# A change to a kernel

A Trainium2 kernel in raw Bass. Each change is traced through the code before it is run; then its result is given, and at the end why.

## The inputs

From the reference program:

~~~python
D_MODEL = 1024
BATCH = 1
SEQ = 512
DEPTH = 2
PLE_DIM = 256
HEAD_DIM = 64
CHUNK = 128
A_HEADS = 4
A_WIDTH = A_HEADS * HEAD_DIM
B_HEADS = 6
B_WIDTH = B_HEADS * HEAD_DIM
RET_THETA = 10000.0
C_HEADS = 6
C_KV_HEADS = 2
C_GROUP = C_HEADS // C_KV_HEADS
C_WIDTH = C_HEADS * HEAD_DIM
C_KV_WIDTH = C_KV_HEADS * HEAD_DIM
WINDOW = 128
ROPE_THETA = 500000.0
ROPE_DIM = HEAD_DIM // 4
MIX_WIDTH = A_WIDTH + B_WIDTH + C_WIDTH
IN_SIZES = (A_WIDTH, A_WIDTH, B_WIDTH, B_WIDTH, B_WIDTH, B_WIDTH, C_WIDTH, C_KV_WIDTH, C_KV_WIDTH)
IN_WIDTH = 2 * A_WIDTH + 4 * B_WIDTH + C_WIDTH + 2 * C_KV_WIDTH
D_FF = ((8 * D_MODEL + 3 * 256 - 1) // (3 * 256)) * 256
EPS = 1e-6
NEG_INF = -1e30
kernel_name = 'hymba_style_gmlp_retention_swa_hybrid'
_drawn_inputs = setup_inputs
def setup_inputs(seed: int = 0) -> dict:
    key = jax.random.key(seed)
    ks = jax.random.split(key, 19)
    f32 = jnp.float32
    def nrm(k, shape, scale):
        return jax.random.normal(k, shape, f32) * scale
    def gain(k, shape):
        return 1.0 + 0.1 * jax.random.normal(k, shape, f32)
    return {
        'x': nrm(ks[0], (BATCH, SEQ, D_MODEL), 1.0),
        'p': nrm(ks[1], (DEPTH, BATCH, SEQ, PLE_DIM), 1.0),
        'norm_mix_pre': gain(ks[2], (DEPTH, D_MODEL)),
        'w_in': nrm(ks[3], (DEPTH, D_MODEL, IN_WIDTH), D_MODEL ** -0.5),
        'gmlp_ln_w': gain(ks[4], (DEPTH, A_WIDTH)),
        'gmlp_ln_b': nrm(ks[5], (DEPTH, A_WIDTH), 0.02),
        'gmlp_ws': nrm(ks[6], (DEPTH, A_HEADS, CHUNK, CHUNK), CHUNK ** -0.5),
        'gmlp_bs': 1.0 + nrm(ks[7], (DEPTH, A_HEADS, CHUNK), 0.1),
        'ret_gn_w': gain(ks[8], (DEPTH, B_WIDTH)),
        'attn_sinks': nrm(ks[9], (DEPTH, C_HEADS), 0.5),
        'w_out': nrm(ks[10], (DEPTH, MIX_WIDTH, D_MODEL), MIX_WIDTH ** -0.5),
        'norm_mix_post': gain(ks[11], (DEPTH, D_MODEL)),
        'norm_ffn_pre': gain(ks[12], (DEPTH, D_MODEL)),
        'w_ffn_in': nrm(ks[13], (DEPTH, D_MODEL, 2 * D_FF), D_MODEL ** -0.5),
        'w_ffn_out': nrm(ks[14], (DEPTH, D_FF, D_MODEL), D_FF ** -0.5),
        'norm_ffn_post': gain(ks[15], (DEPTH, D_MODEL)),
        'w_ple_gate': nrm(ks[16], (DEPTH, D_MODEL, D_MODEL), D_MODEL ** -0.5),
        'w_ple_proj': nrm(ks[17], (DEPTH, PLE_DIM, D_MODEL), PLE_DIM ** -0.5),
        'ple_norm': gain(ks[18], (DEPTH, D_MODEL)),
    }
def setup_inputs(seed=0):
    import zlib
    import numpy as np
    out = dict(_drawn_inputs(seed))
    spreads = {}
    factors = {'gmlp_ln_b': 6.022, 'attn_sinks': 3.251}
    for name, (base, spread) in spreads.items():
        noise = np.random.default_rng([zlib.crc32(name.encode()), seed]).standard_normal(out[name].shape)
        drawn = base * np.exp(spread * noise) if base else spread * noise
        out[name] = jnp.asarray(drawn.astype(out[name].dtype))
    for name, factor in factors.items():
        out[name] = (out[name] * factor).astype(out[name].dtype)
    return out
~~~

## The kernel

This version passes the check below. Parts that the changes do not touch are left out, as marked.

~~~python
import numpy as np
import concourse.bass as bass
from concourse import mybir
F32 = mybir.dt.float32
F32R = mybir.dt.float32r
BF16 = mybir.dt.bfloat16
I32 = mybir.dt.int32
ALU = mybir.AluOpType
ACT = mybir.ActivationFunctionType
AX = mybir.AxisListType
P = 128
D = 1024
S = 512
TILES = S // P
KD = D // P
HD = 64
A_HEADS = 4
B_HEADS = 6
C_HEADS = 6
BW = B_HEADS * HD
AW = A_HEADS * HD
FF = 2816
FCH = FF // P
PLE = 256
EPS = 1e-6
NEG = -1e30
SLOTS = 3
RAWS = 3
PIECE = 1024
GROUPS = {
    "ckv": (2 * AW + 5 * BW, 256),
    "cq": (2 * AW + 4 * BW, BW),
    "bk": (2 * AW + BW, BW),
    "bq": (2 * AW, BW),
    "bv": (2 * AW + 2 * BW, BW),
    "a": (0, 2 * AW),
    "bg": (2 * AW + 3 * BW, BW),
}
GNAMES = list(GROUPS)
def plan_strips():
    strips = []
    for g, (_, width) in GROUPS.items():
        n = 1 if width == 256 else 2
        strips += [("in", g, i) for i in range(n)]
    strips += [("out", None, i) for i in (3, 2, 1, 0)]
    strips += [("ffn", None, j) for j in range(FCH)]
    strips += [("fo", None, i) for i in range(FCH // 2)]
    strips += [("ple", None, 0)]
    strips += [("gate", None, i) for i in range(4)]
    return strips
STRIPS = plan_strips()
NS = len(STRIPS)
SIDX = {s: i for i, s in enumerate(STRIPS)}
def plan_mixers():
    at = {}
    def put(u, *e):
        at.setdefault(u, []).append(e)
    for c in range(TILES):
        put(9 + c, "swa_T", c)
        u = (13, 18, 24, 29)[c]
        for step, name in ((0, "swa_cur"), (1, "swa_prev"), (4, "swa_PT"), (6, "swa_o"), (9, "swa_yT")):
            put(u + step, name, c)
        u = 34 + 4 * c
        for step, name in ((0, "ret_T"), (2, "ret_sc"), (3, "ret_o")):
            put(u + step, name, c)
        put(41 + c, "gmlp_v", c)
        put(42 + c, "gmlp_n", c)
    for c in range(TILES):
        put(48 + c, "ret_norm", c)
        put(50 + c, "ret_yT", c)
    return at
def plan_schedule(depth):
    ev = []
    strips = {kind: [s for s in STRIPS if s[0] == kind] for kind, _, _ in STRIPS}
    ins, o, f, fo, g = (strips[kind] for kind in ("in", "out", "ffn", "fo", "gate"))
    ple = ("ple", None, 0)
    layer = 0
    def add(*e, lay=None):
        ev.append((layer if lay is None else lay, e))
    def mm(strip, m, lay=None):
        add("mm", strip, m, lay=lay)
    def close(strip):
        add("conv", SIDX[strip] + SLOTS)
    def tail(pair, renew, after):
        lay = layer + (after == "mix")
        for m in range(TILES):
            mm(pair[0], m)
            if m >= 1:
                add(*renew, m - 1)
            if m >= 2 and after != "mix":
                add("T", after, m - 2, lay=lay)
            if m >= 1 and after == "ffn":
                add("pre", after, m - 1, lay=lay)
            if m == TILES - 1:
                close(pair[0])
            mm(pair[1], m)
            if m >= 1 and after == "mix" and lay < depth:
                add("T", after, m - 1, lay=lay)
                if m < TILES - 1:
                    add("pre", after, m - 1, lay=lay)
    for m, stage in ((0, "T"), (0, "conv"), (0, "pre")):
        add("conv", 0) if stage == "conv" else add(stage, "mix", m)
    for layer in range(depth):
        if layer == 0:
            mm(ins[0], 0)
            add("T", "mix", 1)
            add("pre", "mix", 1)
            add("conv", 1)
            mm(ins[0], 1)
            add("T", "mix", 2)
            add("pre", "mix", 2)
            mm(ins[0], 2)
            add("conv", 2)
            add("T", "mix", 3)
            add("pre", "mix", 3)
            mm(ins[1], 0)
            mm(ins[1], 1)
            mm(ins[0], 3)
            close(ins[0])
        at = plan_mixers()
        u = 4
        for s in ins[1:]:
            for m in range(TILES):
                if u >= 6:
                    mm(s, m)
                for e in at.pop(u, ()):
                    add(*e)
                u += 1
            close(s)
        mm(o[0], 0)
        for e in at.pop(52):
            add(*e)
        mm(o[1], 0)
        for e in at.pop(53):
            add(*e)
        add("gmlp_mix")
        mm(o[0], 1)
        mm(o[1], 1)
        add("gmlp_yT")
        mm(o[0], 2)
        mm(o[1], 2)
        assert not at, at
        mm(o[0], 3)
        close(o[0])
        mm(o[1], 3)
        close(o[1])
        tail(o[2:], ("post", "mix"), "ffn")
        add("post", "mix", 3)
        close(o[3])
        mm(f[0], 0)
        add("T", "ffn", 2)
        add("pre", "ffn", 3)
        mm(f[1], 0)
        add("T", "ffn", 3)
        mm(f[2], 0)
        for j in range(3):
            mm(f[j], 1)
            close(f[j])
            add("mid", j)
        for j in range(3, FCH):
            mm(f[j], None)
            close(f[j])
            add("mid", j)
        for s in fo[:-2]:
            for m in (2, 3, 0, 1):
                mm(s, m)
            close(s)
        tail(fo[-2:], ("post", "ffn"), "gate")
        add("post", "ffn", 3)
        mm(ple, 0)
        add("T", "gate", 2)
        close(fo[-1])
        mm(ple, 1)
        add("T", "gate", 3)
        add("post", "ple", 0)
        mm(ple, 2)
        add("post", "ple", 1)
        mm(ple, 3)
        close(ple)
        add("post", "ple", 2)
        add("post", "ple", 3)
        for s in g[:2]:
            for m in range(TILES):
                mm(s, m)
            close(s)
        tail(g[2:], ("gated",), "mix")
        nxt = layer + 1
        if nxt < depth:
            add("gated", 3)
            mm(ins[0], 0, nxt)
            close(g[3])
            mm(ins[0], 1, nxt)
            add("T", "mix", 3, lay=nxt)
            add("pre", "mix", 2, lay=nxt)
            add("pre", "mix", 3, lay=nxt)
            mm(ins[0], 2, nxt)
            mm(ins[1], 0, nxt)
            mm(ins[1], 1, nxt)
            mm(ins[0], 3, nxt)
            add("conv", SIDX[ins[0]] + SLOTS, lay=nxt)
        else:
            add("gated", 3)
    return ev
ACT_EVAC = ["ckv", "cq", "bv", "a", "bg"]
DVE_EVAC = ["bk", "bq"]
POSTS = ["mix", "ffn", "ple"]
TSTAGES = ["mix", "ffn", "gate"]
def small_tables():
    f = np.float32
    pos = np.arange(S, dtype=f)
    def angles(half, theta):
        inv = (1.0 / (f(theta) ** (np.arange(half, dtype=f) / f(half)))).astype(f)
        a = (pos[:, None] * inv[None, :]).astype(f).reshape(TILES, P, half).transpose(1, 0, 2)
        return np.cos(a).astype(f).reshape(P, -1), np.sin(a).astype(f).reshape(P, -1)
    rc, rs = angles(HD // 2, 10000.0)
    sc, ss = angles(HD // 8, 500000.0)
    i = np.arange(P)
    lower_t = (i[:, None] <= i[None, :]).astype(f)
    upper_t = (i[:, None] > i[None, :]).astype(f)
    later = (i[None, :] > i[:, None]).astype(np.int32)
    g = np.log(1.0 - 2.0 ** (-5.0 - np.arange(B_HEADS, dtype=np.float64)))
    qs = np.exp((i[:, None] + 1.0) * g[None, :])
    ks = np.exp(-(i[:, None] + 1.0) * g[None, :]) * HD ** -0.5
    gc = np.exp(P * g)
    gcol = np.stack([np.where(i < HD, gc[2 * j], gc[2 * j + 1]) for j in range(3)], 1)
    table = np.concatenate([np.eye(P), rc, rs, sc, ss, lower_t, upper_t, qs, ks, gcol], 1)
    return np.ascontiguousarray(table.astype(f)), later
TABLE_COLS = {}
_at = 0
for _n, _w in (("ident", P), ("rcos", 128), ("rsin", 128), ("scos", 32), ("ssin", 32), ("lowT", P),
               ("upT", P), ("qs", 6), ("ks", 6), ("gcol", 3)):
    TABLE_COLS[_n] = (_at, _at + _w)
    _at += _w
TABLE_W = _at
def build_trunk(nc, depth, x_in, p_t, pre_mix, w_in, ln_w, ln_b, ws_t, bs_t, gn_w, sinks, w_out,
                post_mix, pre_ffn, w_ffn_in, w_ffn_out, post_ffn, w_gate, w_ple, ple_norm,
                table, later, out):
    KB = 1024
    BASE = (nc.sbuf_base + 31) // 32 * 32
    def place(name, shape, dt, kb):
        return nc.alloc_sbuf_tensor_at(name, shape, dt, offset=BASE + int(kb * KB))
    x = place("x", [P, TILES, D], F32, 0)
    h_hi = place("h_hi", [P, KD, S], F32R, 16)
    h_lo = place("h_lo", [P, KD, S], F32R, 32)
    mid_hi = place("mid_hi", [P, FCH, S], F32R, 48)
    mid_lo = place("mid_lo", [P, FCH, S], F32R, 92)
    raw = [place(f"raw{i}", [P, PIECE], F32, 136 + 4 * i) for i in range(RAWS)]
    w_hi = [place(f"w_hi{i}", [P, 2 * PIECE], F32R, 148 + 8 * i) for i in range(SLOTS)]
    w_lo = [place(f"w_lo{i}", [P, 2 * PIECE], F32R, 172 + 8 * i) for i in range(SLOTS)]
    post_w = place("post_w", [P, D], F32, 196)
    mix_col = place("mix_col", [P, KD], F32, 204.21875)
    tab = place("tab", [P, TABLE_W], F32, 200)
    later_m = place("later_m", [P, P], I32, 202.84375)
    tiny = place("tiny", [P, 216], F32, 203.34375)
    gnw = place("gnw", [P, BW], F32, 204.25)
    lnw = place("lnw", [P, AW], F32, 205.75)
    lnb = place("lnb", [P, AW], F32, 206.75)
    silu_g = place("silu_g", [P, S], F32, 205.75)
    y_hi = place("y_hi", [P, KD, S], F32R, 48)
    y_lo = place("y_lo", [P, KD, S], F32R, 64)
    bg = place("bg", [P, TILES, BW], F32, 80)
    bv = place("bv", [P, TILES, BW], F32, 86)
    bk = place("bk", [P, TILES, BW], F32, 92)
    bq = place("bq", [P, TILES, BW], F32, 98)
    kqT = place("kqT", [P, 2, 3, P], F32, 104)
    scm = place("scm", [P, 2, 3, P], F32, 107)
    prob = [place(f"prob{i}", [P, C_HEADS, P], F32, (110, 48)[i]) for i in range(2)]
    ptl = [place(f"ptl{i}", [P, C_HEADS, P], F32, (113, 64)[i]) for i in range(2)]
    ptu = [place(f"ptu{i}", [P, C_HEADS, P], F32, (116, 54)[i]) for i in range(2)]
    swa_y = [place(f"swa_y{i}", [P, C_HEADS, HD], F32, (110, 48)[i]) for i in range(2)]
    cq = [place(f"cq{i}", [P, BW], F32, 113 + 1.5 * i) for i in range(2)]
    ck = place("ck", [P, TILES, P], F32, 116)
    rope_x = place("rope_x", [P, BW], F32, 119)
    rope_a = place("rope_a", [P, BW], F32, 120.5)
    rope_b = place("rope_b", [P, BW], F32, 122)
    ret_oc = bq
    ret_y = bk
    ret_sq = place("ret_sq", [P, BW], F32, 120.5)
    cT = place("cT", [P, 4, S], F32, 123.5)
    uv = place("uv", [P, TILES, 2 * AW], F32, 123.5)
    cv = place("cv", [P, TILES, P], F32, 131.5)
    wsT = place("wsT", [P, A_HEADS, P], F32, 133.5)
    vn = place("vn", [P, TILES, AW], F32, 110)
    vsq = place("vsq", [P, AW], F32, 115)
    state = place("state", [P, 3, P], F32, 196)
    upd = place("upd", [P, D], F32, 92)
    xn = [place(f"xn{i}", [P, D], F32, 96 + 4 * i) for i in range(2)]
    junk = place("junk", [P, D], BF16, 104)
    pre_w = place("pre_w", [P, D], F32, 106)
    ple_n = place("ple_n", [P, TILES, D], F32, 48)
    ple_w = place("ple_w", [P, D], F32, 64)
    p_raw = place("p_raw", [P, 2, S], F32, 68)
    p_hi = place("p_hi", [P, 2, S], F32R, 72)
    p_lo = place("p_lo", [P, 2, S], F32R, 76)
    sig = place("sig", [P, D], F32, 80)
    def T_(name):
        a, b = TABLE_COLS[name]
        return tab[:, a:b]
    tiny_at = [0]
    def small(n):
        a = tiny_at[0]
        tiny_at[0] += n
        return tiny[:, a:a + n]
    bs = small(A_HEADS)
    snk = small(C_HEADS)
    ss_post = [small(2) for _ in range(2)]
    r_post = [small(1) for _ in range(2)]
    ss_pre = [small(1) for _ in range(2)]
    t_pre = small(1)
    t_post = small(1)
    r_pre = [small(1) for _ in range(2)]
    r_mix = [small(1) for _ in range(TILES)]
    nsnk = small(C_HEADS)
    half_neg = small(6)
# ... lines 315 to 329 left out
    banks = [nc.alloc_psum_tensor(f"bank{i}", [P, 512], F32) for i in range(8)]
    sems = {}
    def sem(name):
        sems[name] = nc.alloc_semaphore(name)
        return sems[name]
# ... lines 335 to 415 left out
    def y_count(layer, e):
        return len(order_yT) - order_yT[::-1].index((layer, e))
    order_T = [(layer, *e[1:]) for layer, e in schedule if e[0] == "T"]
    def t_count(layer, stage, m, half=1):
        return 2 * order_T.index((layer, stage, m)) + half + 1
    order_post = [(layer, *e[1:]) for layer, e in schedule if e[0] == "post"]
    def post_count(layer, stage, m):
        return order_post.index((layer, stage, m)) + 1
    def post_used(n):
        layer, stage, m = order_post[n - 1]
        if stage == "ple":
            return ple_ready, layer * TILES + m + 1
        return x_new, x_count(layer, stage, m)
    def x_count(layer, stage, m):
        return layer * 3 * TILES + TSTAGES.index(stage) * TILES + m + 1
    def pre_count(layer, stage, m):
        return layer * 2 * TILES + (TILES if stage == "ffn" else 0) + m + 1
    def xn_count(layer, m):
        return layer * TILES + m + 1
    def mm_count(layer, strip, m):
        return order_mm[(layer, strip, m)] + 1
    def used_count(g):
        return last_use[g] + 1
    def group_final(gname):
        n = 1 if GROUPS[gname][1] == 256 else 2
        return ("in", gname, n - 1)
    def evac(layer, gname, m):
        if gname in ACT_EVAC:
            return evac_act, layer * 4 * len(ACT_EVAC) + 4 * ACT_EVAC.index(gname) + m + 1
        return evac_dve, layer * 4 * len(DVE_EVAC) + 4 * DVE_EVAC.index(gname) + m + 1
    def pieces(g):
        layer, (kind, name, i) = g // NS, STRIPS[g % NS]
        def view(w, k0, kn, c0, cn):
            return w[layer, k0 * P:(k0 + kn) * P, c0:c0 + cn].rearrange("(k p) c -> p k c", p=P)
        if kind == "in":
            c0, width = GROUPS[name]
            kn = KD // (1 if width == 256 else 2)
            return [view(w_in, i * kn + j * kn // 2, kn // 2, c0, width) for j in range(2)]
        if kind == "ffn":
            return [view(w_ffn_in, 0, KD, j * FF + i * P, P) for j in range(2)]
        w = {"out": w_out, "fo": w_ffn_out, "gate": w_gate, "ple": w_ple}[kind]
        return [view(w, 2 * i + j, 1, 0, D) for j in range(2)]
    def piece_size(g):
        kind, name, _ = STRIPS[g % NS]
        return GROUPS[name][1] * (4 if GROUPS[name][1] == 256 else 2) if kind == "in" else PIECE
    def in_parts(g, j):
        kind, name, i = STRIPS[g % NS]
        n = piece_size(g)
        if kind != "in":
            return [(slice(0, n), None)]
        width = GROUPS[name][1]
        kn = n // width
        k0 = (i * 2 + j) * kn
        return [(slice(k * width, (k + 1) * width), k0 + k) for k in range(kn)]
    def swa_bank(c, g):
        return banks[4 + 2 * (c % 2) + g]
    def ret_y_bank(c):
        return banks[7] if c < TILES - 1 else banks[5]
    with nc.Block() as block:
        @block.sync
        def _(sp):
            def load_x(m):
                sp.dma_start(x[:, m, :], x_in[m * P:(m + 1) * P, :]).then_inc(x_loaded[m], 16)
# ... lines 479 to 481 left out
            for g in range(depth * NS):
# ... lines 483 to 497 left out
                if s == SIDX[("ffn", None, 6)]:
                    sp.wait_ge(x_new, x_count(layer, "mix", 3))
                    sp.dma_start(post_w[:], post_ffn[layer:layer + 1, :].partition_broadcast(P)).then_inc(post_w_loaded, 16)
                if s == SIDX[("ple", None, 0)]:
# ... lines 502 to 525 left out
        def _(pe):
            def mm3(out_ap, a_hi, a_lo, b_hi, b_lo, start, stop):
                pe.matmul(out_ap, a_hi, b_hi, start=start, stop=False, skip_group_check=True)
                pe.matmul(out_ap, a_hi, b_lo, start=False, stop=False, skip_group_check=True)
                return pe.matmul(out_ap, a_lo, b_hi, start=False, stop=stop, skip_group_check=True)
            def ts(m):
                return slice(m * P, (m + 1) * P)
            def mm_in(layer, g, strip, m):
# ... lines 534 to 537 left out
                if i == 0:
# ... lines 539 to 541 left out
                    else:
                        pe.wait_ge(h_lo_ready, t_count(layer, "mix", m))
                hi = w_hi[g % SLOTS][:, 0:kn * width].rearrange("p (k c) -> p k c", k=kn)
                lo = w_lo[g % SLOTS][:, 0:kn * width].rearrange("p (k c) -> p k c", k=kn)
# ... lines 546 to 552 left out
            def mm_rows(a_hi, a_lo, k0, g, m, first, final):
                for k in range(2):
                    for half in range(2):
                        c = slice(k * D + half * 512, k * D + half * 512 + 512)
                        last = mm3(banks[2 * m + half][:, :], a_hi[:, k0 + k, ts(m)], a_lo[:, k0 + k, ts(m)],
                                   w_hi[g % SLOTS][:, c], w_lo[g % SLOTS][:, c],
                                   first and k == 0, final and k == 1)
                return last
            def mm_ffn(layer, g, strip, m):
                j = strip[2]
                cols = slice(0, S) if m is None else slice(m * S // 2, (m + 1) * S // 2)
                for part in range(2):
                    for k in range(KD):
                        c = slice(part * PIECE + k * P, part * PIECE + (k + 1) * P)
                        last = mm3(banks[2 * (j % 4) + part][:, cols], w_hi[g % SLOTS][:, c],
                                   w_lo[g % SLOTS][:, c], h_hi[:, k, cols], h_lo[:, k, cols],
                                   k == 0, k == KD - 1)
                return last
# ... lines 571 to 612 left out
            def transposes(layer, stage, m):
                src = x[:, m, :]
                if stage == "gate":
                    pe.wait_ge(x_new, x_count(layer, "ffn", m))
                elif stage == "mix" and layer == 0:
                    pe.wait_ge(x_loaded[m], 16)
                elif stage == "mix":
                    pe.wait_ge(x_new, x_count(layer - 1, "gate", m))
                else:
# ... lines 622 to 630 left out
            def rows(g):
                return slice(HD * g, HD * (g + 1))
# ... lines 633 to 768 left out
        def _(act):
            def y_split(layer, e, bank, dst):
                n = y_count(layer, e)
                act.wait_ge(y_T, n)
                act.activation(dst, bank, ACT.Copy).then_inc(y_hi_ready, 1)
            def conv(g):
                if g >= depth * NS:
                    return
# ... lines 777 to 790 left out
            def after_squares():
                if squares[0]:
                    act.wait_ge(pre_sq, squares[0])
                if squares[1]:
                    act.wait_ge(post_sq, squares[1])
            def pre(layer, stage, m):
                n = pre_count(layer, stage, m)
                if layer == 0 and stage == "mix":
                    act.wait_ge(x_loaded[m], 16)
                elif stage == "mix":
                    act.wait_ge(x_new, x_count(layer - 1, "gate", m))
                else:
                    act.wait_ge(x_new, x_count(layer, "mix", m))
                if n > 2:
                    act.wait_ge(pre_r, n - 2)
# ... lines 806 to 809 left out
            def split_T(layer, stage, m):
                for half in range(2):
                    dst = h_hi[:, 4 * half:4 * half + 4, m * P:(m + 1) * P]
                    act.wait_ge(x_T, t_count(layer, stage, m, half))
                    src = banks[2 * m + half][:, :].rearrange("p (k t) -> p k t", k=4)
                    act.activation(dst, src, ACT.Copy).then_inc(h_hi_ready, 1)
            for layer, e in schedule:
                kind = e[0]
                if kind == "conv":
                    conv(layer * NS + e[1])
                elif kind == "T":
                    split_T(layer, e[1], e[2])
                elif kind == "post":
                    _, stage, m = e
                    n = post_count(layer, stage, m)
                    strip = {"mix": ("out", None, 0), "ffn": ("fo", None, FCH // 2 - 1),
                             "ple": ("ple", None, 0)}[stage]
                    act.wait_ge(mm_done, mm_count(layer, strip, m))
# ... lines 828 to 835 left out
                    if stage == "ffn" and m == 0:
                        act.wait_ge(p_loaded, 16 * (layer + 1))
                        act.activation(p_hi[:], p_raw[:], ACT.Copy).then_inc(p_hi_ready, 1)
                elif kind == "pre":
                    pre(layer, e[1], e[2])
                elif kind == "gated":
                    m = e[1]
# ... lines 843 to 903 left out
                elif kind == "mm" and e[1][0] == "in":
# ... lines 905 to 909 left out
                    if name == "ckv":
                        act.wait_ge(pre_r, pre_count(layer, "mix", m))
                        act.activation(ck[:, m, :], banks[m][:, 0:P], ACT.Copy, scale=r_mix[m])
                        act.activation(cv[:, m, :], banks[m][:, P:2 * P], ACT.Copy, scale=r_mix[m]).then_inc(evac_act, 1)
# ... lines 914 to 929 left out
        def _(pool):
            steps = [0]
            def step(ins):
                steps[0] += 1
                ins.then_inc(pool_step, 1)
                pool.wait_ge(pool_step, steps[0])
            pool.memset(half_neg, -0.5).then_inc(pool_init, 1)
            pool.memset(neg_big, NEG).then_inc(pool_init, 1)
            pool.wait_ge(pool_init, 2)
            def pre(layer, stage, m):
                n = pre_count(layer, stage, m)
                pool.wait_ge(pre_sq, n)
                if stage == "ffn" and xn_count(layer, m) > 2:
                    pool.wait_ge(xn_ready, xn_count(layer, m) - 2)
                if n > 1:
                    pool.wait_ge(pre_r, n - 1)
                step(pool.tensor_scalar(t_pre, ss_pre[n % 2], EPS, None, ALU.add))
                pool.tensor_tensor(r_mix[m] if stage == "mix" else r_pre[n % 2], t_pre, half_neg[:, 0:1],
                                   ALU.pow).then_inc(pre_r, 1)
            for layer, e in schedule:
                kind = e[0]
                if kind == "post":
# ... lines 952 to 959 left out
                    pool.tensor_tensor(r_post[n % 2], t_post, half_neg[:, 0:1], ALU.pow).then_inc(post_r, 1)
                elif kind == "pre":
                    pre(layer, e[1], e[2])
                elif kind == "swa_cur" and e[1] == 0:
                    pool.wait_ge(ws_loaded, 16 * (layer + 1))
# ... lines 965 to 984 left out
        def _(dve):
            counts = {}
            def done(ins, signal):
                counts[signal.name] = counts.get(signal.name, 0) + 1
                ins.then_inc(signal, 1)
                dve.wait_ge(signal, counts[signal.name])
            def step(ins):
                done(ins, dve_step)
            def heads(ap, n):
                return ap.rearrange("p (h d) -> p h d", h=n)
            def conv(g):
                if g >= depth * NS:
                    return
                n = piece_size(g)
                for j in range(2):
# ... lines 1000 to 1010 left out
                    done(last, lo_ready)
            def pre(layer, m):
                n = pre_count(layer, "ffn", m)
                dve.wait_ge(pre_r, n)
                if xn_count(layer, m) > 2:
                    lay, r = divmod(xn_count(layer, m) - 3, TILES)
                    dve.wait_ge(x_T, t_count(lay, "ffn", r))
                dve.wait_ge(pre_w_loaded, 16 * (layer + 1))
                done(dve.scalar_tensor_tensor(out=xn[(xn_count(layer, m) - 1) % 2][:], in0=x[:, m, :],
                                              scalar=r_pre[n % 2], in1=pre_w[:], op0=ALU.mult, op1=ALU.mult), xn_ready)
            def rope_full(layer, which, m):
# ... lines 1022 to 1024 left out
                if which == 0:
                    dve.wait_ge(pre_r, pre_count(layer, "mix", m))
                done(dve.scalar_tensor_tensor(out=heads(rope_x[:], 6), in0=heads(src, 6), scalar=r_mix[m],
                                              in1=sc[:, :, None].to_broadcast([P, 6, HD]), op0=ALU.mult,
# ... lines 1029 to 1040 left out
            def rope_part(buf, n, m, signal):
                xr = heads(buf, n)[:, :, 0:16].rearrange("p h (s d) -> p h s d", s=2)
                ar = rope_a[:, 0:16 * n].rearrange("p (h s d) -> p h s d", h=n, s=2)
                br = rope_b[:, 0:16 * n].rearrange("p (h s d) -> p h s d", h=n, s=2)
                cos = T_("scos")[:, m * 8:(m + 1) * 8][:, None, None, :].to_broadcast([P, n, 2, 8])
                sin = T_("ssin")[:, m * 8:(m + 1) * 8][:, None, None, :].to_broadcast([P, n, 2, 8])
                done(dve.tensor_tensor(ar, xr, cos, ALU.mult), dve_step)
                step(dve.tensor_tensor(br, xr, sin, ALU.mult))
                done(dve.tensor_tensor(xr[:, :, 0, :], ar[:, :, 0, :], br[:, :, 1, :], ALU.subtract), dve_step)
                done(dve.tensor_tensor(xr[:, :, 1, :], ar[:, :, 1, :], br[:, :, 0, :], ALU.add), signal)
            def y_split(layer, e, bank, hi, lo):
                dve.wait_ge(y_hi_ready, y_count(layer, e))
                done(dve.tensor_tensor(lo, bank, hi.bitcast(F32), ALU.subtract), y_lo_ready)
            def mask3(ap):
                return ap[:, None, :].to_broadcast([P, 3, P])
            dve.wait_ge(pool_init, 2)
            def split_T(layer, stage, m):
                for half in range(2):
                    src = banks[2 * m + half][:, :].rearrange("p (k t) -> p k t", k=4)
                    hi = h_hi[:, 4 * half:4 * half + 4, m * P:(m + 1) * P]
                    lo = h_lo[:, 4 * half:4 * half + 4, m * P:(m + 1) * P]
                    dve.wait_ge(h_hi_ready, t_count(layer, stage, m, half))
                    done(dve.tensor_tensor(lo, src, hi.bitcast(F32), ALU.subtract), h_lo_ready)
            for layer, e in schedule:
                kind = e[0]
                if kind == "conv":
                    conv(layer * NS + e[1])
                elif kind == "T":
                    split_T(layer, e[1], e[2])
                elif kind == "post":
# ... lines 1071 to 1074 left out
                    else:
                        dve.wait_ge(post_w_loaded, 16 * (2 * layer + (1 if stage == "mix" else 2)))
                    dve.wait_ge(post_r, n)
                    wrow = ple_w if stage == "ple" else post_w
# ... lines 1079 to 1089 left out
                    if stage == "ffn" and m == 0:
                        dve.wait_ge(p_hi_ready, layer + 1)
                        done(dve.tensor_tensor(p_lo[:], p_raw[:], p_hi[:].bitcast(F32),
                                          ALU.subtract), p_lo_ready)
                elif kind == "pre":
                    if e[1] == "ffn":
                        pre(layer, e[2])
                elif kind == "gated":
                    m = e[1]
# ... lines 1099 to 1251 left out
_ORDER = ["x_in", "p_t", "pre_mix", "w_in", "ln_w", "ln_b", "ws_t", "bs_t", "gn_w", "sinks", "w_out",
          "post_mix", "pre_ffn", "w_ffn_in", "w_ffn_out", "post_ffn", "w_gate", "w_ple", "ple_norm",
          "table", "later"]
def kernel(x, p, norm_mix_pre, w_in, gmlp_ln_w, gmlp_ln_b, gmlp_ws, gmlp_bs, ret_gn_w, attn_sinks,
# ... lines 1256 to 1275 left out
    for name in _ORDER:
        a = np.ascontiguousarray(values[name])
        arrays[f"in_{name}"] = a
        args.append(nc.dram_tensor(f"in_{name}", a.shape, mybir.dt.from_np(a.dtype), kind="ExternalInput").ap())
    out = nc.dram_tensor("out", [S, D], F32, kind="ExternalOutput").ap()
# ... lines 1281 to 1284 left out
~~~

## The check

Each version is built for the chip and then run in the instruction-level simulator with its race detector on. The run must end, and the outputs must be finite and agree with the reference within bounds. A version can fail by a data race, a semaphore race, a deadlock, NaN or inf, wrong values, a read of memory that it has not written, or a refusal by the build. The simulator fills memory that was never written with NaN and refuses most reads of bytes that still belong to an earlier tile.

## Change 1, to the kernel above

~~~diff
--- before.py
+++ after.py
@@ -98,20 +98,19 @@
                 add("T", after, m - 1, lay=lay)
                 if m < TILES - 1:
                     add("pre", after, m - 1, lay=lay)
-    for m, stage in ((0, "T"), (0, "conv"), (0, "pre")):
+    for m, stage in ((0, "T"), (0, "conv"), (1, "T"), (0, "pre")):
         add("conv", 0) if stage == "conv" else add(stage, "mix", m)
     for layer in range(depth):
         if layer == 0:
             mm(ins[0], 0)
-            add("T", "mix", 1)
-            add("pre", "mix", 1)
+            add("T", "mix", 2)
             add("conv", 1)
             mm(ins[0], 1)
-            add("T", "mix", 2)
+            add("pre", "mix", 1)
+            add("T", "mix", 3)
+            add("conv", 2)
+            mm(ins[0], 2)
             add("pre", "mix", 2)
-            mm(ins[0], 2)
-            add("conv", 2)
-            add("T", "mix", 3)
             add("pre", "mix", 3)
             mm(ins[1], 0)
             mm(ins[1], 1)
~~~

### Trace

1. The diff, hunk by hunk.
- The opening tuple gains `(1, "T")` between `conv 0` and `pre 0`. Tile 1's transpose, on banks 2 and 3, is now queued before the first matmul.
- After `mm(ins[0], 0)`, `T 1` and `pre 1` go and `T 2` takes their place, on banks 4 and 5.
- After `mm(ins[0], 1)`, `T 2` and `pre 2` become `pre 1`, `T 3`, `conv 2`.
- `pre 2` now comes after `mm(ins[0], 2)`, directly before `pre 3`. `conv 2` and `T 3` come before that matmul.
- Touched: `order_T` and the `h_hi_ready`, `h_lo_ready`, `x_T`, `pre_sq` and `pre_r` traffic. No shapes or addresses change.

2. New layer 0 order: `T0, conv0, T1, pre0, mm0, T2, conv1, mm1, pre1, T3, conv2, mm2, pre2, pre3, mm(cq,0), mm(cq,1), mm3`. Every compute engine walks the same `schedule`, so this is also each such engine's program order for the events that it handles.

3. Are the transpose counts still right? `order_T` is built from the schedule. The T order is still 0, 1, 2, 3, so `t_count(0,"mix",m)` gives 2, 4, 6, 8 at `half=1`. The order of T events among themselves has not changed, and these numbers are the same as before.

4. Could the earlier transposes collide with a matmul bank? The `ckv` evacuation reads `banks[m]`. Tile m is transposed into banks 2m and 2m+1, as `split_T` reads them.
- `mm0` writes bank 0, which T0 used. `pe.wait_ge(h_lo_ready, t_count(layer, "mix", m))` is printed in one branch for strip part 0; the branch condition is left out.
- T1 on banks 2 and 3 meets no earlier user in layer 0. T2 takes banks 4 and 5, T3 takes 6 and 7, and no matmul has written those yet.
- `mm2` writes bank 2 after T1, and T1's split is before T2's in the count.
The moved T events show no new bank overlap.

5. Do the conversions move past anything they need? `conv 0, 1, 2` keep their relative order and fill slots 0, 1 and 2 for the first time (`SLOTS = 3`). `conv 2` now precedes `mm2`, yet slot 2 has had no earlier matmul to release it. The body of `conv` is partly left out, but no slot is reused here.

6. Does each `ckv` evacuation still find its scale? On the Activation engine, an `mm` event of an `in` strip runs, for `ckv`:
`act.wait_ge(pre_r, pre_count(layer, "mix", m))`
and then the copies with `scale=r_mix[m]`. `pre_count(0,"mix",m) = m + 1`, so the values required are 1 for m=0, 2 for m=1, 3 for m=2 and 4 for m=3.
`GROUPS["ckv"]` has width 256, so it is one strip and `group_final` is part 0; nothing printed postpones the evacuation to a later event.

7. Who raises `pre_r`? Only Pool's `pre`, in `pool.tensor_tensor(r_mix[m] ..., ALU.pow).then_inc(pre_r, 1)`, once per `pre` event. It first executes `pool.wait_ge(pre_sq, n)`, with n = 1 for tile 0 and n = 2 for tile 1.
Who raises `pre_sq`? The Vector engine handles `pre` only under `if e[1] == "ffn"`. The Activation engine handles every `pre`: it waits for `x_loaded[m]` there, and its `after_squares` tracks `pre_sq`. The increment itself is in the left-out tail of that `pre`, but no other engine has a mix-stage producer among the printed lines.

8. First trip, m=0: Activation runs `pre0`, Pool sees `pre_sq` = 1 and sets `pre_r` = 1. Activation then reaches `mm0`, and its wait for 1 is met.
Second trip, m=1: Activation passes `T2` and `conv1`, then reaches `mm1` and waits for `pre_r` >= 2. Its own `pre1` is the next event in its stream, behind that wait. Pool, at `pre1`, waits for `pre_sq` >= 2, which `pre1` on Activation would supply. The cycle is Activation → Pool → Activation.
The Trainium skill describes the ScalarE queue as strict FIFO, so the later square cannot overtake the wait.

9. The old order put `pre1` before `mm1` and `pre2` before `mm2`. Layer 1 does so too: `tail` adds `pre 0` and `pre 1` before `mm(ins[0], 1, nxt)`, and `pre 2` precedes `mm(ins[0], 2, nxt)`. In the new layer 0, m=2 would block the same way (it needs 3, with `pre2` later). At m=3 the order is sound, because `pre3` precedes `mm3`.

10. Weighing: the moved transposes and conversions close on the printed lines. The `pre1`/`mm1` inversion blocks on every schedule, with nothing read wrongly beforehand. The remaining doubt is the left-out lines around the evacuation and the square. The forecast is a hang in layer 0, at the evacuation of `ckv` tile 1.

Verdict before the run: it deadlocks (chance of passing: 4 in 100).

### Result

The version deadlocked.

~~~text
DeadlockException: Deadlock detected!
simulate(): machine quiescent with 11 timeline(s) still parked — deadlock:
  Core 0: PL waits for ACT, ACT waits for PL.
  Core 0: PL is stuck at I-9283 (EventSemaphore, just before kernel.py:945): pre_sq (Sem128) is 1 and must be >= 2. ACT I-7865 (Activation, kernel.py:807) would add 1, but comes 3 instructions after I-7861, where ACT is stuck; 14 more instructions would add to it.
  Core 0: ACT is stuck at I-7861 (Activation, kernel.py:911): pre_r (Sem129) is 1 and must be >= 2. PL I-9286 (TensorTensor, kernel.py:946) would add 1, but comes 2 instructions after I-9283, where PL is stuck; 14 more instructions would add to it.
  Core 0: PE is stuck at I-737 (EventSemaphore, just before kernel.py:527): evac_act (Sem131) is 1 and must be >= 2. ACT I-7862 (Activation, kernel.py:912) would add 1, but comes 1 instruction after I-7861, where ACT is stuck; 38 more instructions would add to it.
  Core 0: DVE is stuck at I-9645 (TensorTensor, kernel.py:1046): evac_act (Sem131) is 1 and must be >= 2. ACT I-
~~~

## Trying a fix

Steps 8 and 9 found it: ACT, at line 911 for ckv tile 1, needs pre_r 2 while its own square at 807 lies behind; PL needs pre_sq 2. A repair must queue `pre 1` before its matmul event, and `pre 2` likewise.

~~~diff
--- before.py
+++ after.py
@@ -106,10 +106,10 @@
             add("T", "mix", 2)
             add("conv", 1)
+            add("pre", "mix", 1)
             mm(ins[0], 1)
-            add("pre", "mix", 1)
             add("T", "mix", 3)
             add("conv", 2)
+            add("pre", "mix", 2)
             mm(ins[0], 2)
-            add("pre", "mix", 2)
             add("pre", "mix", 3)
             mm(ins[1], 0)
~~~

Each `pre m` now stands before `mm(ins[0], m)`, so the waits for `pre_r` 2 and 3 have their squares ahead of them. The counts keep their order, and the early transposes and `conv 2` stay where the change put them. The risk lies in left-out waits on banks, raw pieces or x loads that the earlier transposes may cross. The banks and the three first-use slots look free, so a pass is likely. Chance of passing: 91 in 100.

The patched version passed the check.

The run confirms that the two moves remove the deadlock and that the early transposes and `conv 2` pass beside them; the patched version was not run on a chip. This cures the fault and adds no more order than the waits need. It gives up the change's placing of `pre 1` and `pre 2` behind their matmuls, though `pre 1` still follows `T 2` and `conv 1`. The move of `pre 2` was not tested alone, and no further place to mend shows in the printed lines.

## Why change 1 failed

The deciding rule comes from the code and the message: an in-order engine cannot meet a wait whose supply depends on its own later instruction. The Trainium skill's TensorE page calls the ScalarE queue strict FIFO. Before the change, each layer 0 `pre` stood ahead of the matmul event of its tile. A chip would very likely hang too (not run): the skill's hang page names unsatisfiable semaphore waits as a usual cause.

The trace in hindsight. The forecast was right, by the true cause. Step 8 decided it, resting on steps 6 and 7, and all three hold.

Recounted: `t_count` gives 2, 4, 6, 8, and the layer 1 order in step 9 does put `pre` 0, 1 and 2 before the matmuls that need them.

Step 7 left the `pre_sq` increment to left-out lines; the message settles that an ACT Activation adds it. Step 4 left a branch condition open and step 5 the body of `conv`. The deadlock does not test those, but the patched version, which keeps the moved transposes and conversions, passed in the simulator.

To carry over. When events of a shared schedule are reordered, take each wait in an event that was moved, or that another event was moved past, and check that the increment it needs, followed through the other engines, does not depend on a later event of the waiting engine itself.
